# A change to a kernel

A Trainium2 kernel in Tile for eight cores. Each change is traced through the code before it is run; then its result is given, and at the end why.

## The inputs

From the reference program:

~~~python
D_MODEL = 1024
BATCH = 1
SEQ = 512
DEPTH = 2
N_MIXERS = 2
Q_BLOCK = 128
NORM_EPS = 1e-6
FOX_HEADS = 16
FOX_HEAD_DIM = D_MODEL // FOX_HEADS
FOX_WIDTH = FOX_HEADS * FOX_HEAD_DIM
MLA_HEADS = 16
MLA_NOPE_DIM = 64
MLA_ROPE_DIM = 32
MLA_V_DIM = 64
MLA_Q_RANK = 384
MLA_KV_RANK = 256
ROPE_BASE = 10000.0
D_FF = 2816
CONV_WIDTH = 3
N_FOX_LAYERS = (DEPTH + 1) // 2
N_MLA_LAYERS = DEPTH // 2
kernel_name = 'hybrid_fox_mla_convffn_adaln'
_drawn_inputs = setup_float32
def setup_float32(seed: int = 0) -> dict:
    key = jax.random.key(0)
    ks = jax.random.split(key, 20)
    D = D_MODEL
    nrm = jax.random.normal
    f32 = jnp.float32
    x = nrm(ks[0], (BATCH, SEQ, D), f32)
    c = nrm(ks[1], (BATCH, D), f32)
    ada_w = nrm(ks[2], (DEPTH, 2, D, 3 * D), f32) * D ** -0.5
    ada_b = 0.02 * nrm(ks[3], (DEPTH, 2, 3 * D), f32)
    fox_w_in = nrm(ks[4], (N_FOX_LAYERS, D, 3 * FOX_WIDTH + FOX_HEADS), f32) * D ** -0.5
    fox_w_in = fox_w_in.at[..., 3 * FOX_WIDTH:].multiply(0.1)
    fox_b_f = jnp.linspace(2.0, 6.0, FOX_HEADS, dtype=f32)[None, :] + 0.1 * nrm(ks[5], (N_FOX_LAYERS, FOX_HEADS), f32)
    fox_w_o = nrm(ks[6], (N_FOX_LAYERS, FOX_WIDTH, D), f32) * FOX_WIDTH ** -0.5
    mla_w_a = nrm(ks[7], (N_MLA_LAYERS, D, MLA_Q_RANK + MLA_KV_RANK + MLA_ROPE_DIM), f32) * D ** -0.5
    mla_g_q = 1.0 + 0.02 * nrm(ks[8], (N_MLA_LAYERS, MLA_Q_RANK), f32)
    mla_g_kv = 1.0 + 0.02 * nrm(ks[9], (N_MLA_LAYERS, MLA_KV_RANK), f32)
    mla_w_uq = nrm(ks[10], (N_MLA_LAYERS, MLA_Q_RANK, MLA_HEADS * (MLA_NOPE_DIM + MLA_ROPE_DIM)), f32) * MLA_Q_RANK ** -0.5
    mla_w_ukv = nrm(ks[11], (N_MLA_LAYERS, MLA_KV_RANK, MLA_HEADS * (MLA_NOPE_DIM + MLA_V_DIM)), f32) * MLA_KV_RANK ** -0.5
    mla_w_o = nrm(ks[12], (N_MLA_LAYERS, MLA_HEADS * MLA_V_DIM, D), f32) * (MLA_HEADS * MLA_V_DIM) ** -0.5
    ffn_w_in = nrm(ks[13], (DEPTH, D, 2 * D_FF), f32) * D ** -0.5
    ffn_conv_w = nrm(ks[14], (DEPTH, CONV_WIDTH, 2 * D_FF), f32) * CONV_WIDTH ** -0.5
    ffn_conv_b = 0.02 * nrm(ks[15], (DEPTH, 2 * D_FF), f32)
    ffn_w_out = nrm(ks[16], (DEPTH, D_FF, D), f32) * D_FF ** -0.5
    final_g = 1.0 + 0.02 * nrm(ks[17], (D,), f32)
    return {'x': x, 'c': c, 'ada_w': ada_w, 'ada_b': ada_b,
            'fox_w_in': fox_w_in, 'fox_b_f': fox_b_f, 'fox_w_o': fox_w_o,
            'mla_w_a': mla_w_a, 'mla_g_q': mla_g_q, 'mla_g_kv': mla_g_kv,
            'mla_w_uq': mla_w_uq, 'mla_w_ukv': mla_w_ukv, 'mla_w_o': mla_w_o,
            'ffn_w_in': ffn_w_in, 'ffn_conv_w': ffn_conv_w, 'ffn_conv_b': ffn_conv_b,
            'ffn_w_out': ffn_w_out, 'final_g': final_g}
def setup_float32(seed=0):
    import zlib
    import numpy as np
    out = dict(_drawn_inputs(seed))
    spreads = {}
    factors = {'mla_g_q': 8.0, 'mla_g_kv': 8.0, 'ffn_conv_b': 3.645, 'final_g': 2.886}
    for name, (base, spread) in spreads.items():
        noise = np.random.default_rng([zlib.crc32(name.encode()), seed]).standard_normal(out[name].shape)
        drawn = base * np.exp(spread * noise) if base else spread * noise
        out[name] = jnp.asarray(drawn.astype(out[name].dtype))
    for name, factor in factors.items():
        out[name] = (out[name] * factor).astype(out[name].dtype)
    return out
def setup_inputs():
    return {k: jnp.asarray(v).astype(jnp.bfloat16) for k, v in setup_float32(0).items()}
~~~

## The kernel

This version passes the check below. Parts that the changes do not touch are left out, as marked.

~~~python
import numpy as np
import ml_dtypes
from concourse import mybir
import concourse.bass as bass
BF = mybir.dt.bfloat16
F32 = mybir.dt.float32
H = mybir.dt.float16
AF = mybir.ActivationFunctionType
ALU = mybir.AluOpType
AXX = mybir.AxisListType.X
G = [list(range(8))]
D, S, NK = 1024, 512, 8
T = 256
NCH = S // T
EPS = 1e-6
NEG = -1e30
FFW = [128, 128, 96]
def input_shard_spec():
    ax = ("core_a", "core_b", "hbm")
    return {
        "ada_w": (None, None, None, ax),
        "ffn_w_out": (None, ax, None),
        "mla_w_uq": (None, None, ax),
        "mla_w_ukv": (None, None, ax),
        "fox_w_o": (None, None, ax),
        "mla_w_o": (None, None, ax),
        "final_g": (ax,),
    }
def _consts():
    k = np.arange(128)
    ident = np.eye(128, dtype=np.float32)
    maskq = np.where(k[:, None] >= k[None, :], 0.0, NEG).astype(np.float32)
    maskk = maskq.T.copy()
    tri = np.ones((128, 512), np.float32)
    tri[:, :128] = (k[:, None] <= k[None, :]).astype(np.float32)
    pos = np.arange(S, dtype=np.float32)
    inv = np.float32(10000.0) ** (-np.arange(0, 32, 2, dtype=np.float32) / np.float32(32))
    ang = (pos[:, None] * inv[None, :]).astype(np.float32)
    cos, sin = np.cos(ang).T.astype(np.float32), np.sin(ang).T.astype(np.float32)
    cos2 = np.concatenate([cos, cos], 0)
    sin2 = np.concatenate([-sin, sin], 0)
    qtab = np.concatenate([np.ones((64, S), np.float32), cos2, sin2], 0)
    ktab = np.concatenate([cos2, sin2], 0).T.reshape(4, 128, 64).transpose(1, 0, 2).reshape(128, 256)
    small = np.concatenate([maskq, maskk, tri], 1)
    rope = np.concatenate([qtab, ktab], 1)
    return ident, ident.astype(ml_dtypes.bfloat16), small.astype(ml_dtypes.bfloat16), rope
PIN = ("Pool",)
def _pin(tc, begin, engines):
    dep = mybir.DependencyInfo(mybir.DependencyClass.NoSync, mybir.DependencyReason.DATA)
    last = {}
    for i in list(tc.nc.cur_bb.bb.instructions)[begin:]:
        e = str(i.engine).split(".")[-1]
        if e not in engines:
            continue
        if e in last:
            tc.add_manual_dep(i, last[e].name, dep, reason="traced order")
        last[e] = i
def _interleave(streams):
    clock = 0.0
    ready = [0.0] * len(streams)
    done = [0] * len(streams)
    live = list(range(len(streams)))
    while live:
        best = None
        for i in live:
            if i > 0 and (i - 1) in live and done[i - 1] <= done[i]:
                continue
            k = (max(ready[i], clock), i)
            if best is None or k < best:
                best = k
        i = best[1]
        try:
            d, lat = next(streams[i])
        except StopIteration:
            live.remove(i)
            continue
        done[i] += 1
        clock = max(clock, ready[i]) + d
        ready[i] = clock + lat
def kernel(tc, ins, outs):
    nc = tc.nc
    out = outs[0]
    pe, dve, act, pool, sp = nc.tensor, nc.vector, nc.scalar, nc.gpsimd, nc.sync
    c_id, c_idb, c_small, c_rope = _consts()
    d_id = nc.inline_tensor(c_id, name="cst_id")
    d_idb = nc.inline_tensor(c_idb, name="cst_idb")
    d_small = nc.inline_tensor(c_small, name="cst_small")
    d_rope = nc.inline_tensor(c_rope, name="cst_rope")
    pid = sp.partition_id()
    pidv = dve.partition_id()
    DEP = mybir.DependencyInfo(mybir.DependencyClass.Sync, mybir.DependencyReason.DATA)
    from contextlib import ExitStack
    with ExitStack() as es:
        P = es.enter_context(tc.sbuf_pool(name="persist", bufs=1))
        W = es.enter_context(tc.sbuf_pool(name="work", bufs=2))
        PS = es.enter_context(tc.psum_pool(name="ps", bufs=8))
        def sb(shape, dt, name):
            return P.tile(shape, dt, name=name)
        def sh(shape, dt, name, tag):
            return P.tile(shape, dt, name=name, tag=tag)
        def wk(shape, dt, name, bufs=2):
            return W.tile(shape, dt, name=name, tag=name, bufs=bufs)
        def ps(shape, dt=F32, name="acc"):
            return PS.tile(shape, dt, name=name, tag="acc")
        flight = []
        def ld(dst, src, gate=None, depth=5):
            i = sp.dma_start(out=dst, in_=src)
            if gate is not None:
                tc.add_manual_dep(i.ins, gate.ins.name, DEP, reason="bulk load after this")
            if len(flight) >= depth and depth:
                tc.add_manual_dep(i.ins, flight[-depth].ins.name, DEP, reason="bounded loads in flight")
            flight.append(i)
# ... lines 113 to 115 left out
        def load_ada(i, f):
            adaw[i] = sb([128, 8, 384], BF, f"adaw{i}")
            v = ins["ada_w"][i // 2, i % 2].rearrange("(p k) m -> p k m", k=8)
            for k in range(0, 8, 4):
                f(adaw[i][:, k:k + 4, :], v[:, k:k + 4, :])
        plain = lambda d, s_: sp.dma_start(out=d, in_=s_)
        ident_b = sb([128, 128], BF, "ident_b")
        act.dma_start(out=ident_b[:], in_=d_idb[:, :])
        load_ada(0, plain)
        xtok = sh([128, 4, D], BF, "xtok", "slotA")
# ... lines 126 to 132 left out
        adab_r = sb([96, 128], BF, "adab_r")
        act.dma_start(out=adab_r[:], in_=ins["ada_b"].rearrange("l s (g p) -> (l s g) p", p=128))
        bfb = sb([128, 2], BF, "bfb")
        wqkv = sb([128, 8, 386], BF, "wqkv")
        wo = [sb([128, 8, 128], BF, f"wo{i}") for i in range(2)]
        wfi = [sb([128, 8, 704], BF, "wfi0"), None]
# ... lines 139 to 165 left out
        def load_ffn(l):
            v = ins["ffn_w_in"][l].rearrange("(k p) m -> p k m", p=128)
            for k in range(0, 8, 2):
                for g in range(2):
                    ld(wfi[l][:, k:k + 2, 352 * g:352 * g + 352], v[:, k:k + 2, bass.ds(pid * 352 + 2816 * g, 352)])
            v = ins["ffn_w_out"][l]
            for j in range(3):
                w = FFW[j]
                ld(wfo[l][0:w, j, :], v[128 * j:128 * j + w, :])
        def load_conv():
            cwv = ins["ffn_conv_w"].rearrange("l t (g c) -> (l t g) c", g=2)
            cbv = ins["ffn_conv_b"].rearrange("l (g c) -> (l g) c", g=2)
            for j, w in enumerate(FFW):
                ld(cwr[12 * j:12 * j + 12, 0:w], cwv[:, bass.ds(pid * 352 + 128 * j, w)])
                ld(cwr[36 + 4 * j:40 + 4 * j, 0:w], cbv[:, bass.ds(pid * 352 + 128 * j, w)])
# ... lines 181 to 192 left out
            for k in (0, 4):
                ld(wo[1][:, k:k + 4, :], v[:, k:k + 4, :])
        ident_h = sb([128, 128], H, "ident_h")
        dve.tensor_copy(ident_h[:], ident)
        ones_b = sb([128, 1], H, "ones_b")
        pool.memset(ones_b[:], 1.0)
        inv_d = sb([16, 1], BF, "inv_d")
        pool.memset(inv_d[:], 1.0 / D)
        Lt = early[:, 4096:5120].rearrange("p (t x m) -> p t x m", t=4, x=2)
        pool.memset(early[:, 4096:5120], 0.0)
        qh = [[sb([128, S], H, f"q{l}{h}") for h in range(2)] for l in range(2)]
        kh = [[sb([128, S], H, f"k{l}{h}") for h in range(2)] for l in range(2)]
        for h in range(2):
            pool.memset(qh[0][h][64:128, :], 0.0)
            pool.memset(kh[0][h][64:128, :], 0.0)
            pool.memset(qh[0][h][64:65, :], 1.0)
            pool.memset(qh[0][h][96:97, :], 1.0)
        vau = [sb([128, 4, 2, 66], H, f"vau{l}") for l in range(2)]
        for l in range(2):
            pool.memset(vau[l][:, :, :, 64:65], 1.0)
        U = [sb([128, 6, T + 2], H, f"u{c}") for c in range(NCH)]
        recv = {}
        recv["mod", 0] = sb([128, 8, 3], F32, "r_mod0")
        recv["mod", 1] = sb([128, 8, 9], F32, "r_mod1")
        for c in range(NCH):
            for nm in ("o0", "p0", "x1"):
                recv[nm, c] = sb([128, 8, T], H, f"r_{nm}{c}")
            recv["o1", c] = recv["x2", c] = recv["o0", c]
            recv["p1", c] = recv["p0", c]
            recv["x3", c] = recv["y", c] = recv["x1", c]
            for nm in ("s1", "s2", "s3", "sy"):
                recv[nm, c] = sb([8, T], H, f"r_{nm}{c}")
            recv["c", c] = sb([128, 8, T // 128 * 80], H, f"r_c{c}")
        alias = ("o1", "x2", "p1", "x3", "y")
        keys = list(recv)
        cc = es.enter_context(tc.collective(replica_groups=G, shared_outs=[recv[k][:] for k in keys if k[0] not in alias], sems=len(keys)))
        semof = {k: cc.sems[i] for i, k in enumerate(keys)}
        def bcast(key, dst, src, **kw):
            inc = cc.remote_dma_broadcast_einops(dst, src, remote_sem=semof[key], **kw)
            cc.wait_inc(semof[key], inc, acquire=[recv[key][:]])
        cs = sb([128, 8], H, "cs")
        cth = sb([128, 8], F32, "cth")
        act.activation(cth[:], cT[:], AF.Tanh, scale=0.5)
        chf = sb([128, 8], F32, "chf")
        dve.tensor_scalar(chf[:], cT[:], 0.5, None, ALU.mult)
        dve.scalar_tensor_tensor(cs[:], cth[:], 1.0, chf[:], ALU.add, ALU.mult)
        adab = sb([128, 96], F32, "adab")
        mods = [sb([128, 24], F32, f"mods{i}") for i in range(4)]
        modh = [sb([128, 8], H, f"modh{i}") for i in range(4)]
        own = [sb([128, 3], F32, f"own{i}") for i in range(4)]
        def ada_mm(i, snd, o):
            mp = ps([128, 3], F32, "mp")
            for m in range(3):
                for k in range(8):
                    pe.matmul(mp[:, m:m + 1], lhsT=adaw[i][:, k, 128 * m:128 * m + 128], rhs=cs[:, k:k + 1], start=(k == 0), stop=(k == 7))
            return dve.tensor_copy(snd[:, o:o + 3], mp[:])
        def ada_recv(i, src):
            v = mods[i][:].rearrange("p (r m) -> p r m", r=8)
            dve.tensor_tensor(v, src, adab[:, 24 * i:24 * i + 24].rearrange("p (r m) -> p r m", r=8), ALU.add)
            dve.tensor_copy(modh[i][:], mods[i][:, 0:8])
            dve.tensor_scalar(mods[i][:, 8:16], mods[i][:, 8:16], 1.0, None, ALU.add)
            dve.tensor_copy(own[i][:], mods[i][:].rearrange("p (j k) -> p j k", k=8)[:, :, bass.ds(pidv, 1)].rearrange("p j o -> p (j o)"))
        snd0 = sb([128, 3], F32, "modsnd0")
        g0 = ada_mm(0, snd0, 0)
        bcast(("mod", 0), recv["mod", 0][:], snd0[:], repeat="R p f -> S p R f")
        load_fox(g0)
        for i in (1, 2, 3):
            load_ada(i, ld)
        load_conv()
# ... lines 262 to 265 left out
        dve.tensor_copy(adab[:], abp[:])
        I32 = mybir.dt.int32
        def rsqrt(v, n):
            y = wk([128, 8], F32, "rsy", 6)
            t = wk([128, 8], F32, "rst", 6)
            y, t = y[:, 0:n], t[:, 0:n]
            dve.tensor_scalar(y.bitcast(I32), v.bitcast(I32), -0.5, 1597463007.0, ALU.mult, ALU.add)
            for _ in range(2):
                dve.scalar_tensor_tensor(t, y, 0.5, y, ALU.mult, ALU.mult)
                dve.tensor_tensor(t, t, v, ALU.mult)
                dve.scalar_tensor_tensor(y, t, 1.5, y, ALU.subtract, ALU.mult)
            return y
        def rcols(src, n):
            nt = T // 128
            p = ps([128, nt], F32, "rc")
            for t in range(nt):
                pe.matmul(p[:, t:t + 1], lhsT=src[0:n, 128 * t:128 * t + 128], rhs=inv_d[0:n, :], start=True, stop=True)
            v = wk([128, nt], F32, "rcv", 4)
            dve.tensor_scalar(v[:], p[:], EPS, None, ALU.add)
            return rsqrt(v[:], nt)
        def rbcast(r, dst, n=T):
            p = ps([128, n], F32, "rb")
            for t in range(n // 128):
                pe.matmul(p[:, 128 * t:128 * t + 128], lhsT=r[:, t:t + 1].to_broadcast([128, 128]), rhs=ident_f[:], start=True, stop=True)
            act.copy(dst, p[:])
        xT = sb([128, S], F32, "xT")
        ss0 = sb([128, 4], F32, "ss0")
        hT = early[:, 0:4096].rearrange("p (k s) -> p k s", k=8)
        xo = sb([128, 4, 128], BF, "xo")
        pts = [ps([128, 2, S], BF, "xtp") for _ in range(4)]
        for t in range(4):
            if t % 2 == 0:
                j = wk([128, D], BF, "junk", 1)
                act.activation(j[:], xtok[:, t, :], AF.Square, accum_out=ss0[:, t:t + 1])
            else:
                j = wk([128, D], BF, "junk2", 1)
                dve.scalar_tensor_tensor(j[:], xtok[:, t, :], 1.0, xtok[:, t, :], ALU.mult, ALU.mult, accum_out=ss0[:, t:t + 1])
            for k in range(8):
                pe.transpose(pts[k // 2][:, k % 2, 128 * t:128 * t + 128], xtok[:, t, 128 * k:128 * k + 128], ident)
        ada_recv(0, recv["mod", 0][:])
        for k in range(8):
            src, dst = pts[k // 2][:, k % 2, :], hT[:, k, :]
            if k % 2 == 0:
                dve.tensor_scalar(dst, src, mods[0][:, 8 + k:9 + k], None, ALU.mult)
            else:
                act.activation(dst, src, AF.Copy, scale=mods[0][:, 8 + k:9 + k])
        v0 = sb([128, 4], F32, "v0")
        dve.tensor_scalar(v0[:], ss0[:], 1.0 / D, EPS, ALU.mult, ALU.add)
        r0 = rsqrt(v0[:], 4)
        R0 = sb([128, S], F32, "R0")
        pb = ps([128, 132], F32, "shb")
        for j in range(2):
            for k in range(8):
                pe.matmul(pb[:, 130 + j:131 + j], lhsT=wqkv[:, k, 128 * j:128 * j + 128], rhs=modh[0][:, k:k + 1], start=(k == 0), stop=(k == 7))
        for k in range(8):
            pe.matmul(pb[:, 0:130], lhsT=modh[0][:, k:k + 1].to_broadcast([128, 128]), rhs=wqkv[:, k, 256:386], start=(k == 0), stop=(k == 7))
        bqk = sb([128, 2], F32, "bqk")
        dve.tensor_scalar(bqk[:, 0:1], pb[:, 130:131], 0.125, None, ALU.mult)
        dve.tensor_copy(bqk[:, 1:2], pb[:, 131:132])
        bv = sb([128, 130], F32, "bv")
        dve.tensor_copy(bv[:, 0:128], pb[:, 0:128])
        dve.tensor_tensor(bv[:, 128:130], pb[:, 128:130], bfb[:], ALU.add)
        fx = sb([128, 4, 2], F32, "fx")
        pvs = [ps([128, 130], F32, "v") for _ in range(4)]
        for k in range(8):
            for t in range(4):
                pe.matmul(pvs[t][:], lhsT=hT[:, k, 128 * t:128 * t + 128], rhs=wqkv[:, k, 256:386], start=(k == 0), stop=(k == 7))
        for t in range(4):
            dve.scalar_tensor_tensor(fx[:, t, :], pvs[t][:, 128:130], r0[:, t:t + 1], bv[:, 128:130], ALU.mult, ALU.add)
        rbcast(r0, R0[:], S)
        ab = sb([128, 4, 2], F32, "ab")
        dve.scalar_tensor_tensor(ab[:], fx[:], -1.0, fx[:], ALU.mult, ALU.max)
        ex = sb([128, 4, 2], F32, "ex")
        act.activation(ex[:], ab[:], AF.Exp, scale=-1.0)
        lnt = sb([128, 4, 2], F32, "lnt")
        act.activation(lnt[:], ex[:], AF.Ln, bias=1.0)
        warm = sb([128, 1], F32, "warm")
        act.activation(warm[:], lnt[:, 0, 0:1], AF.Exp)
        nlf = sb([128, 4, 2], F32, "nlf")
        dve.scalar_tensor_tensor(nlf[:], fx[:], 0.0, lnt[:], ALU.min, ALU.subtract)
        for d in range(2):
            hi = Lt[:, :, 0, :].rearrange("p t (h d c) -> p t h d c", h=2, d=2)[:, :, :, d, 0]
            lo = Lt[:, :, 1, :].rearrange("p t (h d c) -> p t h d c", h=2, d=2)[:, :, :, d, 0]
            dve.tensor_scalar(hi, nlf[:], -1.0, None, ALU.mult)
            dve.scalar_tensor_tensor(lo, nlf[:], -1.0, hi, ALU.mult, ALU.subtract)
        pqk = []
        for j in range(2):
            p = ps([128, S], F32, "qk")
            for k in range(8):
                pe.matmul(p[:], lhsT=wqkv[:, k, 128 * j:128 * j + 128], rhs=hT[:, k, :], start=(k == 0), stop=(k == 7))
            pqk.append(p)
        for c in range(NCH):
            cs_, ce = c * T, (c + 1) * T
            for j, dstt, sc in ((0, qh[0], 0.125), (1, kh[0], 1.0)):
                tmp = wk([128, T], F32, "f32t", 4)
                dve.tensor_tensor(tmp[:], pqk[j][:, cs_:ce], R0[:, cs_:ce], ALU.mult)
                act.activation(dstt[0][0:64, cs_:ce], tmp[0:64, :], AF.Identity, bias=bqk[0:64, j:j + 1], scale=sc)
                dve.tensor_scalar(dstt[1][0:64, cs_:ce], tmp[64:128, :], sc, bqk[64:128, j:j + 1], ALU.mult, ALU.add)
            for t in range(2 * c, 2 * c + 2):
                dve.scalar_tensor_tensor(vau[0][:, t, :, 0:64], pvs[t][:, 0:128].rearrange("p (h d) -> p h d", h=2), r0[:, t:t + 1], bv[:, 0:128].rearrange("p (h d) -> p h d", h=2), ALU.mult, ALU.add)
        for c in range(NCH):
            cs_, ce = c * T, (c + 1) * T
            pc = ps([128, T], F32, "cum")
            nk = ce // 128
            for i in range(nk):
                for x in range(2):
                    o = max(0, 128 * i - cs_)
                    rhs = tri[:, 0:T - o] if 128 * i >= cs_ else tri[:, 128:128 + T]
                    pe.matmul(pc[:, o:T], lhsT=Lt[:, i, x, :], rhs=rhs, start=(i == 0 and x == 0), stop=(i == nk - 1 and x == 1))
            for h in range(2):
# ... lines 376 to 382 left out
        def attention(l, c, key):
            cs_, ce = c * T, (c + 1) * T
            qts = list(range(cs_ // 128, ce // 128))
            nk = ce // 128
            oT = wk([128, T], H, "oT")
            negm = wk([128, 2, T // 128], BF, "negm")
            for h in range(2):
                for qi, qt in enumerate(qts):
                    n = (qt + 1) * 128
                    p = ps([128, 512], F32, "S")
                    pe.matmul(p[:, 0:n], lhsT=qh[l][h][:, 128 * qt:128 * qt + 128], rhs=kh[l][h][:, 0:n], start=True, stop=False)
                    pe.matmul(p[:, n - 128:n], lhsT=ident, rhs=maskq, start=False, stop=True)
                    dve.tensor_reduce(negm[:, h, qi:qi + 1], p[:, 0:n], AXX, ALU.max, negate=True)
                yield (0.4 + 0.3 * c, 0.3)
            yield (0.0, 0.5)
            pTs = []
            for h in range(2):
                pT = wk([128, 4, T], H, f"pT{h}")
                pTs.append(pT)
                for i0 in range(0, nk, 2):
                    st = ps([128, 2, T], F32, "ST")
                    for i in (i0, i0 + 1):
                        lo = max(0, 128 * i - cs_)
                        pe.matmul(st[:, i - i0, lo:T], lhsT=kh[l][h][:, 128 * i:128 * i + 128], rhs=qh[l][h][:, cs_ + lo:ce], start=True, stop=False)
                        for qi, qt in enumerate(qts):
                            if qt < i:
                                continue
                            dst = st[:, i - i0, 128 * qi:128 * qi + 128]
                            pe.matmul(dst, lhsT=negm[:, h, qi:qi + 1].to_broadcast([128, 128]), rhs=ident, start=False, stop=(qt != i and qt == qts[-1]))
                            if qt == i:
                                pe.matmul(dst, lhsT=ident, rhs=maskk, start=False, stop=(qt == qts[-1]))
                    lo0, lo1 = max(0, 128 * i0 - cs_), max(0, 128 * (i0 + 1) - cs_)
                    if lo0 == lo1:
                        act.activation(pT[:, i0:i0 + 2, lo0:T], st[:, :, lo0:T], AF.Exp)
                    else:
                        act.activation(pT[:, i0, lo0:T], st[:, 0, lo0:T], AF.Exp)
                        act.activation(pT[:, i0 + 1, lo1:T], st[:, 1, lo1:T], AF.Exp)
                yield (0.6 + 0.6 * c, 0.2)
            yield (0.0, 0.4)
            pt = ps([128, T], H, "oTp")
            for qi, qt in enumerate(qts):
                av = ps([128, 2, 66], F32, "av")
                for h in range(2):
                    for i in range(qt + 1):
                        pe.matmul(av[:, h, 0:65], lhsT=pTs[h][:, i, 128 * qi:128 * qi + 128], rhs=vau[l][:, i, h, 0:65], start=(i == 0), stop=(i == qt))
                rec = wk([128, 2], F32, "rec", 4)
                dve.reciprocal(rec[:], av[:, :, 64])
                oq = wk([128, 128], H, "oq", 4)
                act.activation(oq[:, 0:64], av[:, 0, 0:64], AF.Copy, scale=rec[:, 0:1])
                dve.tensor_scalar(oq[:, 64:128], av[:, 1, 0:64], rec[:, 1:2], None, ALU.mult)
                if qi == 0:
                    first = oq
            yield (0.4 + 0.3 * c, 0.8)
            for qi, q_ in enumerate((first, oq)):
                pe.transpose(pt[:, 128 * qi:128 * qi + 128], q_[:], ident_h[:])
            dve.tensor_copy(oT[:], pt[:])
            bcast((key, c), recv[key, c][:], oT[:], repeat="R p f -> S p R f")
            yield (0.1, 3.2)
        def update(p, gate, c):
            dve.scalar_tensor_tensor(xT[:, c * T:(c + 1) * T], p[:], gate, xT[:, c * T:(c + 1) * T], ALU.mult, ALU.add)
        def send_x(c, scale, key, skey):
            xc = xT[:, c * T:(c + 1) * T]
            xs = wk([128, T], H, "xs")
            dve.tensor_scalar(xs[:], xc, scale, None, ALU.mult)
            bcast((key, c), recv[key, c][:], xs[:], repeat="R p f -> S p R f")
            sq = wk([128, T], H, "sq")
            act.activation(sq[:], xc, AF.Square)
            p = ps([1, T], F32, "ssp")
            pe.matmul(p[:], lhsT=ones_b[:], rhs=sq[:], start=True, stop=True)
            ssb = wk([1, T], H, "ssb")
            dve.tensor_copy(ssb[:], p[:])
            bcast((skey, c), recv[skey, c][:], ssb[:], repeat="R p f -> S (R p) f")
        def attn_out(l, c, sub, scale, key, skey):
            p = ps([128, T], F32, "wo")
            ok = recv[f"o{l}", c]
            for k in range(8):
                pe.matmul(p[:], lhsT=wo[l][:, k, :], rhs=ok[:, k, :], start=(k == 0), stop=(k == 7))
            update(p, own[sub][:, 2:3], c)
            yield (1.0, 0.6)
            send_x(c, scale, key, skey)
            yield (0.1, 3.2)
        def get_R(skey, c):
            R = wk([128, T], F32, "R", 3)
            rbcast(rcols(recv[skey, c], 8), R[:])
            return R
        cw = sb([128, 48], F32, "cw")
        bu = [sb([128, 3, 2], F32, f"bu{l}") for l in range(2)]
        bt = [sb([128, 3, 2], F32, f"bt{l}") for l in range(2)]
        hbt = [sb([128, 3], F32, f"hbt{l}") for l in range(2)]
        nbu = [sb([128, 6, 1], H, f"nbu{l}") for l in range(2)]
        dg = [sb([128, 3, 3, 2, 128], BF, f"dg{l}") for l in range(2)]
        def conv_diag(l):
            for j in range(3):
                w = FFW[j]
                for t in range(3):
                    for g in range(2):
                        ci = 12 * j + l * 6 + t * 2 + g
                        if (t + g) % 2:
                            act.activation(dg[l][0:w, j, t, g, 0:w], ident[0:w, 0:w], AF.Copy, scale=cw[0:w, ci:ci + 1])
                        else:
                            dve.tensor_scalar(dg[l][0:w, j, t, g, 0:w], ident[0:w, 0:w], cw[0:w, ci:ci + 1], None, ALU.mult)
        def conv_prep():
            cwp = ps([128, 48], BF, "cwp")
            pe.transpose(cwp[:], cwr[:], ident[0:48, 0:48])
            dve.tensor_copy(cw[:], cwp[:])
            for v in (cw[:, 0:36].rearrange("p (j x g) -> p j x g", j=3, g=2)[:, :, :, 1],
                      cw[:, 36:48].rearrange("p (j x g) -> p j x g", j=3, g=2)[:, :, :, 1]):
                dve.tensor_scalar(v, v, 0.5, None, ALU.mult)
        def ffn_bias(l):
            sub = 2 * l + 1
            p = ps([128, 6], F32, "bias")
            for j in range(3):
                w = FFW[j]
                for g in range(2):
                    off = 352 * g + 128 * j
                    for k in range(8):
                        pe.matmul(p[0:w, 2 * j + g:2 * j + g + 1], lhsT=wfi[l][:, k, off:off + w], rhs=modh[sub][:, k:k + 1], start=(k == 0), stop=(k == 7))
            dve.memset(bu[l][:], 0.0)
            dve.tensor_copy(bu[l][:, 0:2, :], p[:, 0:4].rearrange("p (j g) -> p j g", g=2))
            dve.tensor_copy(bu[l][0:96, 2, :], p[0:96, 4:6])
            dve.tensor_scalar(nbu[l][:], bu[l][:].rearrange("p j (g o) -> p (j g) o", o=1), -1.0, None, ALU.mult)
            tap = cw[:, 0:36].rearrange("p (j l t g) -> p l t j g", j=3, l=2, t=3)
            s = wk([128, 3, 2], F32, "s3")
            dve.tensor_tensor(s[:], tap[:, l, 0], tap[:, l, 1], ALU.add)
            dve.tensor_tensor(s[:], s[:], tap[:, l, 2], ALU.add)
            dve.tensor_tensor(s[:], s[:], bu[l][:], ALU.mult)
            dve.tensor_tensor(bt[l][:], s[:], cw[:, 36:48].rearrange("p (j l g) -> p l j g", j=3, l=2)[:, l], ALU.add)
            dve.tensor_scalar(hbt[l][:], bt[l][:, :, 0], 0.5, None, ALU.mult)
        def ffn(l, c):
# ... lines 512 to 517 left out
            def w_in(j):
                w = FFW[j]
                p = ps([128, 2, T], F32, "ffi")
                pins.append(p)
                for g in range(2):
                    off = 352 * g + 128 * j
                    for k in range(8):
                        pe.matmul(p[0:w, g, :], lhsT=wfi[l][:, k, off:off + w], rhs=xk[:, k, :], start=(k == 0), stop=(k == 7))
            def evac(j, R):
                w, m0 = FFW[j], 2 * j
                if c > 0:
                    dve.tensor_copy(u[0:w, m0:m0 + 2, 0:2], U[c - 1][0:w, m0:m0 + 2, T:T + 2])
                dve.tensor_tensor(u[0:w, m0:m0 + 2, 2:T + 2], pins[j][0:w], R[0:w, :].unsqueeze(1).to_broadcast([w, 2, T]), ALU.mult)
# ... lines 531 to 558 left out
            R = get_R(f"s{2 * l + 1}", c)
# ... lines 560 to 579 left out
            yield (0.9, 4.0)
        def ffn_sum(l, c, scale, key, skey):
            p = ps([128, T], F32, "sum")
            for k in range(8):
                pe.matmul(p[:], lhsT=ident, rhs=recv[f"p{l}", c][:, k, :], start=(k == 0), stop=(k == 7))
            update(p, own[2 * l + 1][:, 2:3], c)
            yield (1.05, 0.6)
            send_x(c, scale, key, skey)
            yield (0.1, 3.0)
        nt = T // 128
        wuq = sb([128, 3, 2, 128], H, "wuq")
        wuk = sb([128, 2, 128], H, "wuk")
        wuv = sb([128, 2, 128], H, "wuv")
        bAr = sb([128, 112], F32, "bAr")
        gc = sb([128, 5], F32, "gc")
        krt = [sb([128, nt, 128], H, f"krt{c}") for c in range(NCH)]
        for c in range(NCH):
            pool.memset(krt[c][:], 0.0)
        def mla_prep():
            pg = ps([128, 5], BF, "gT")
            pe.transpose(pg[:], gqk[:], ident[0:5, 0:5])
            dve.tensor_copy(gc[:], pg[:])
            for b in range(3):
                src = uq_r[:, b, :].rearrange("p (h e) -> p h e", h=2)
                dve.tensor_scalar(wuq[:, b, :, 0:96], src, gc[:, b:b + 1], None, ALU.mult)
                dve.tensor_copy(wuq[:, b, :, 96:112], wuq[:, b, :, 80:96])
                dve.tensor_copy(wuq[:, b, :, 112:128], wuq[:, b, :, 64:80])
            for b in range(2):
                src = ukv_r[:, b, :].rearrange("p (h e) -> p h e", h=2)
                dve.tensor_scalar(wuk[:, b, :].rearrange("p (h e) -> p h e", h=2), src[:, :, 0:64], gc[:, 3 + b:4 + b], None, ALU.mult)
                dve.tensor_scalar(wuv[:, b, :].rearrange("p (h e) -> p h e", h=2), src[:, :, 64:128], gc[:, 3 + b:4 + b], None, ALU.mult)
            p = ps([128, 112], F32, "biasA")
            for k in range(8):
                pe.matmul(p[:], lhsT=modh[2][:, k:k + 1].to_broadcast([128, 128]), rhs=wa_f[:, k, :], start=(k == 0), stop=(k == 7))
            dve.tensor_copy(bAr[:], p[:])
        def mla_a(c):
            cs_, ce = c * T, (c + 1) * T
            xk = recv["x2", c]
            p = ps([128, nt, 112], F32, "mla_a")
            for t in range(nt):
                for k in range(8):
                    pe.matmul(p[:, t, :], lhsT=xk[:, k, 128 * t:128 * t + 128], rhs=wa_f[:, k, :], start=(k == 0), stop=(k == 7))
            r = rcols(recv["s2", c], 8)
            ac = wk([128, nt, 80], H, "ac")
            ar = wk([128, nt, 32], F32, "ar")
            for t in range(nt):
                dve.scalar_tensor_tensor(ac[:, t, :], p[:, t, 0:80], r[:, t:t + 1], bAr[:, 0:80], ALU.mult, ALU.add)
            bcast(("c", c), recv["c", c][:], ac[:].rearrange("p t f -> p (t f)"), repeat="R p f -> S p R f")
            for t in range(nt):
                dve.scalar_tensor_tensor(ar[:, t, :], p[:, t, 80:112], r[:, t:t + 1], bAr[:, 80:112], ALU.mult, ALU.add)
            kt = ktab[:, c * nt:(c + 1) * nt, :]
            t1 = wk([128, nt, 32], F32, "kr1")
            t2 = wk([128, nt, 32], F32, "kr2")
            dve.tensor_tensor(t1[:], ar[:], kt[:, :, 0:32], ALU.mult)
            dve.tensor_tensor(t2[:, :, 0:16], ar[:, :, 16:32], kt[:, :, 32:48], ALU.mult)
            dve.tensor_tensor(t2[:, :, 16:32], ar[:, :, 0:16], kt[:, :, 48:64], ALU.mult)
            for d in range(2):
                dve.tensor_tensor(krt[c][:, :, 64 + 32 * d:96 + 32 * d], t1[:], t2[:], ALU.add)
            yield (1.2, 1.3)
            pk = ps([128, T], H, "krp")
            for t in range(nt):
                pe.transpose(pk[:, 128 * t:128 * t + 128], krt[c][:, t, :], ident_h[:])
            for h in range(2):
                act.copy(kh[1][h][64:128, cs_:ce], pk[64:128, :])
            yield (0.1, 1.5)
        def mla_norm(c):
            rc = recv["c", c]
            ss = wk([128, 2, nt], F32, "ssc")
            js = wk([128, 640], H, "jsq", 1)
            src = [[rc[:, :, 80 * t:80 * t + 48], rc[:, :, 80 * t + 48:80 * t + 80]] for t in range(nt)]
            for t in range(nt):
                act.activation(js[:, 0:384].rearrange("p (r f) -> p r f", r=8), src[t][0], AF.Square, accum_out=ss[:, 0, t:t + 1])
                dve.scalar_tensor_tensor(js[:, 384:640].rearrange("p (r f) -> p r f", r=8), src[t][1], 1.0, src[t][1], ALU.mult, ALU.mult, accum_out=ss[:, 1, t:t + 1])
            v = wk([128, 2, nt], F32, "vc")
            dve.tensor_scalar(v[:, 0, :], ss[:, 0, :], 1.0 / 384, EPS, ALU.mult, ALU.add)
            dve.tensor_scalar(v[:, 1, :], ss[:, 1, :], 1.0 / 256, EPS, ALU.mult, ALU.add)
            r = rsqrt(v[:].rearrange("p a t -> p (a t)"), 2 * nt)
            pq = ps([128, 3, T], H, "cqT")
            pk = ps([128, 2, T], H, "ckvT")
            for t in range(nt):
                cn = wk([128, 640], H, "cn")
                dve.tensor_scalar(cn[:, 384:640].rearrange("p (r f) -> p r f", r=8), src[t][1], r[:, nt + t:nt + t + 1], None, ALU.mult)
                dve.tensor_scalar(cn[:, 0:384].rearrange("p (r f) -> p r f", r=8), src[t][0], r[:, t:t + 1], 96 ** -0.5, ALU.mult, ALU.mult)
                for b in range(2):
                    pe.transpose(pk[:, b, 128 * t:128 * t + 128], cn[:, 384 + 128 * b:512 + 128 * b], ident_h[:])
                for b in range(3):
                    pe.transpose(pq[:, b, 128 * t:128 * t + 128], cn[:, 128 * b:128 * b + 128], ident_h[:])
            cT_ = wk([128, 5, T], H, "cT")
            dve.tensor_copy(cT_[:, 3:5, :], pk[:])
            act.copy(cT_[:, 0:3, :], pq[:])
            return cT_
        def mla_proj(c):
            cs_, ce = c * T, (c + 1) * T
# ... lines 673 to 678 left out
            for h in range(2):
                for b in range(3):
                    pe.matmul(pq[:, h, :], lhsT=wuq[:, b, h, :], rhs=ct[:, b, :], start=(b == 0), stop=(b == 2))
            pv = ps([128, nt, 128], F32, "uv")
            for t in range(nt):
                for b in range(2):
                    pe.matmul(pv[:, t, :], lhsT=ct[:, 3 + b, 128 * t:128 * t + 128], rhs=wuv[:, b, :], start=(b == 0), stop=(b == 1))
            for h in range(2):
                act.copy(kh[1][h][0:64, cs_:ce], pk[64 * h:64 * h + 64, :])
            for h in range(2):
                dve.tensor_tensor(qh[1][h][:, cs_:ce], pq[:, h, :], qtab[:, cs_:ce], ALU.mult)
            act.copy(vau[1][:, c * nt:(c + 1) * nt, :, 0:64], pv[:].rearrange("p t (h d) -> p t h d", h=2))
            yield (1.2, 0.8)
        def output(c):
            ov = out[0].rearrange("(t p) d -> p t d", p=128)
            r = rcols(recv["sy", c], 8)
            for t in range(nt):
                p = ps([128, 8, 128], H, "ot")
                for k in range(8):
                    pe.transpose(p[:, k, :], recv["y", c][:, k, 128 * t:128 * t + 128], ident_h[:])
                o = wk([128, D], BF, "osb")
                pf = p[:].rearrange("p k f -> p (k f)")
                act.activation(o[:, 0:512], pf[:, 0:512], AF.Copy, scale=r[:, t:t + 1])
                dve.tensor_scalar(o[:, 512:1024], pf[:, 512:1024], r[:, t:t + 1], None, ALU.mult)
                sp.dma_start(out=ov[:, c * nt + t, :], in_=o[:])
            yield (1.0, 1.0)
        def stream(c):
            yield from attention(0, c, "o0")
            if c == 0:
                conv_prep()
                conv_diag(0)
                ffn_bias(0)
                yield (1.3, 0.0)
            yield from attn_out(0, c, 0, own[1][:, 1:2], "x1", "s1")
            if c == 0:
                mla_prep()
                yield (1.0, 0.0)
            yield from ffn(0, c)
            yield from ffn_sum(0, c, own[2][:, 1:2], "x2", "s2")
            yield from mla_a(c)
            yield from mla_proj(c)
            if c == 0:
                conv_diag(1)
                ffn_bias(1)
                yield (1.0, 0.0)
            yield from attention(1, c, "o1")
            yield from attn_out(1, c, 2, own[3][:, 1:2], "x3", "s3")
            yield from ffn(1, c)
            yield from ffn_sum(1, c, fg[:], "y", "sy")
            yield from output(c)
        snd1 = sb([128, 9], F32, "modsnd1")
        for i in (1, 2, 3):
            ada_mm(i, snd1, 3 * i - 3)
        bcast(("mod", 1), recv["mod", 1][:], snd1[:], repeat="R p f -> S p R f")
        for i in (1, 2, 3):
            ada_recv(i, recv["mod", 1][:, :, 3 * i - 3:3 * i])
        wfi[1] = sh([128, 8, 704], BF, "wfi1", "slotB")
        wfo[1] = sh([128, 3, D], BF, "wfo1", "slotA")
        load_ffn(1)
        ld(fg[:], ins["final_g"][:].unsqueeze(1))
        begin = len(tc.nc.cur_bb.bb.instructions)
        _interleave([stream(c) for c in range(NCH)])
        _pin(tc, begin, PIN)
~~~

## The check

Each version is built for the chip and then run in the instruction-level simulator with its race detector on. The run must end, and the outputs must be finite and agree with the reference within bounds. A version can fail by a data race, a semaphore race, a deadlock, NaN or inf, wrong values, a read of memory that it has not written, or a refusal by the build. The simulator fills memory that was never written with NaN and refuses most reads of bytes that still belong to an earlier tile. Tile gives a tile its slot at its first write; tiles of one tag take their slots in the order in which the code first writes them, while other ready work may be reordered; a deadlock over slots is found when the kernel is built.

## Change 1, to the kernel above

~~~diff
--- before.py
+++ after.py
@@ -44,7 +44,7 @@
     small = np.concatenate([maskq, maskk, tri], 1)
     rope = np.concatenate([qtab, ktab], 1)
     return ident, ident.astype(ml_dtypes.bfloat16), small.astype(ml_dtypes.bfloat16), rope
-PIN = ("Pool",)
+PIN = ("Pool", "PE")
 def _pin(tc, begin, engines):
     dep = mybir.DependencyInfo(mybir.DependencyClass.NoSync, mybir.DependencyReason.DATA)
     last = {}
@@ -55,7 +55,7 @@
         if e in last:
             tc.add_manual_dep(i, last[e].name, dep, reason="traced order")
         last[e] = i
-def _interleave(streams):
+def _interleave(streams, fill):
     clock = 0.0
     ready = [0.0] * len(streams)
     done = [0] * len(streams)
@@ -69,6 +69,8 @@
             if best is None or k < best:
                 best = k
         i = best[1]
+        if best[0] > clock:
+            fill(best[0] - clock)
         try:
             d, lat = next(streams[i])
         except StopIteration:
@@ -86,6 +88,10 @@
     d_idb = nc.inline_tensor(c_idb, name="cst_idb")
     d_small = nc.inline_tensor(c_small, name="cst_small")
     d_rope = nc.inline_tensor(c_rope, name="cst_rope")
+    c_inv = np.full((10, 1), 256.0 / D, np.float32)
+    c_inv[8, 0] = np.float32(256.0 * EPS).astype(ml_dtypes.bfloat16)
+    c_inv[9, 0] = np.float32(256.0 * EPS) - c_inv[8, 0]
+    d_inv = nc.inline_tensor(c_inv.astype(ml_dtypes.bfloat16), name="cst_inv")
     pid = sp.partition_id()
     pidv = dve.partition_id()
     DEP = mybir.DependencyInfo(mybir.DependencyClass.Sync, mybir.DependencyReason.DATA)
@@ -93,7 +99,8 @@
     with ExitStack() as es:
         P = es.enter_context(tc.sbuf_pool(name="persist", bufs=1))
         W = es.enter_context(tc.sbuf_pool(name="work", bufs=2))
-        PS = es.enter_context(tc.psum_pool(name="ps", bufs=8))
+        PS = es.enter_context(tc.psum_pool(name="ps", bufs=7))
+        PF = es.enter_context(tc.psum_pool(name="psf", bufs=1))
         def sb(shape, dt, name):
             return P.tile(shape, dt, name=name)
         def sh(shape, dt, name, tag):
@@ -102,6 +109,13 @@
             return W.tile(shape, dt, name=name, tag=name, bufs=bufs)
         def ps(shape, dt=F32, name="acc"):
             return PS.tile(shape, dt, name=name, tag="acc")
+        zer = sb([128, 512], BF, "zer")
+        dve.memset(zer[:], 0.0)
+        pfill = PF.tile([128, 512], F32, name="pfill")
+        begin = len(tc.nc.cur_bb.bb.instructions)
+        def fill(gap, duty=0.55):
+            for _ in range(int(gap * duty / 0.24 + 0.5)):
+                pe.matmul(pfill[:], lhsT=zer[:, 0:128], rhs=zer[:], start=True, stop=True)
         flight = []
         def ld(dst, src, gate=None, depth=5):
             i = sp.dma_start(out=dst, in_=src)
@@ -196,8 +210,8 @@
         dve.tensor_copy(ident_h[:], ident)
         ones_b = sb([128, 1], H, "ones_b")
         pool.memset(ones_b[:], 1.0)
-        inv_d = sb([16, 1], BF, "inv_d")
-        pool.memset(inv_d[:], 1.0 / D)
+        inv_d = sb([10, 1], BF, "inv_d")
+        act.dma_start(out=inv_d[:], in_=d_inv[:, :])
         Lt = early[:, 4096:5120].rearrange("p (t x m) -> p t x m", t=4, x=2)
         pool.memset(early[:, 4096:5120], 0.0)
         qh = [[sb([128, S], H, f"q{l}{h}") for h in range(2)] for l in range(2)]
@@ -211,7 +225,7 @@
         for l in range(2):
             pool.memset(vau[l][:, :, :, 64:65], 1.0)
         U = [sb([128, 6, T + 2], H, f"u{c}") for c in range(NCH)]
-        recv = {}
+        recv, stat = {}, {}
         recv["mod", 0] = sb([128, 8, 3], F32, "r_mod0")
         recv["mod", 1] = sb([128, 8, 9], F32, "r_mod1")
         for c in range(NCH):
@@ -221,7 +235,9 @@
             recv["p1", c] = recv["p0", c]
             recv["x3", c] = recv["y", c] = recv["x1", c]
             for nm in ("s1", "s2", "s3", "sy"):
-                recv[nm, c] = sb([8, T], H, f"r_{nm}{c}")
+                stat[nm, c] = sb([10, T], H, f"r_{nm}{c}")
+                pool.memset(stat[nm, c][:], 1.0)
+                recv[nm, c] = stat[nm, c][0:8, :]
             recv["c", c] = sb([128, 8, T // 128 * 80], H, f"r_c{c}")
         alias = ("o1", "x2", "p1", "x3", "y")
         keys = list(recv)
@@ -252,6 +268,7 @@
             dve.tensor_copy(modh[i][:], mods[i][:, 0:8])
             dve.tensor_scalar(mods[i][:, 8:16], mods[i][:, 8:16], 1.0, None, ALU.add)
             dve.tensor_copy(own[i][:], mods[i][:].rearrange("p (j k) -> p j k", k=8)[:, :, bass.ds(pidv, 1)].rearrange("p j o -> p (j o)"))
+        fill(4.0, 1.0)
         snd0 = sb([128, 3], F32, "modsnd0")
         g0 = ada_mm(0, snd0, 0)
         bcast(("mod", 0), recv["mod", 0][:], snd0[:], repeat="R p f -> S p R f")
@@ -269,20 +286,18 @@
             y = wk([128, 8], F32, "rsy", 6)
             t = wk([128, 8], F32, "rst", 6)
             y, t = y[:, 0:n], t[:, 0:n]
-            dve.tensor_scalar(y.bitcast(I32), v.bitcast(I32), -0.5, 1597463007.0, ALU.mult, ALU.add)
-            for _ in range(2):
-                dve.scalar_tensor_tensor(t, y, 0.5, y, ALU.mult, ALU.mult)
-                dve.tensor_tensor(t, t, v, ALU.mult)
-                dve.scalar_tensor_tensor(y, t, 1.5, y, ALU.subtract, ALU.mult)
+            dve.tensor_scalar(y.bitcast(I32), v[:].bitcast(I32), -0.5, 1597463007.0, ALU.mult, ALU.add)
+            for i, b in enumerate((3.0, 12.0)):
+                for j in range(n):
+                    dve.scalar_tensor_tensor(t[:, j:j + 1], y[:, j:j + 1], v[:, j:j + 1], y[:, j:j + 1], ALU.mult, ALU.mult)
+                dve.scalar_tensor_tensor(y, t, b, y, ALU.subtract, ALU.mult)
             return y
-        def rcols(src, n):
+        def rcols(src):
             nt = T // 128
             p = ps([128, nt], F32, "rc")
             for t in range(nt):
-                pe.matmul(p[:, t:t + 1], lhsT=src[0:n, 128 * t:128 * t + 128], rhs=inv_d[0:n, :], start=True, stop=True)
-            v = wk([128, nt], F32, "rcv", 4)
-            dve.tensor_scalar(v[:], p[:], EPS, None, ALU.add)
-            return rsqrt(v[:], nt)
+                pe.matmul(p[:, t:t + 1], lhsT=src[:, 128 * t:128 * t + 128], rhs=inv_d[:], start=True, stop=True)
+            return rsqrt(p, nt)
         def rbcast(r, dst, n=T):
             p = ps([128, n], F32, "rb")
             for t in range(n // 128):
@@ -310,8 +325,8 @@
             else:
                 act.activation(dst, src, AF.Copy, scale=mods[0][:, 8 + k:9 + k])
         v0 = sb([128, 4], F32, "v0")
-        dve.tensor_scalar(v0[:], ss0[:], 1.0 / D, EPS, ALU.mult, ALU.add)
-        r0 = rsqrt(v0[:], 4)
+        dve.tensor_scalar(v0[:], ss0[:], 256.0 / D, 256 * EPS, ALU.mult, ALU.add)
+        r0 = rsqrt(v0, 4)
         R0 = sb([128, S], F32, "R0")
         pb = ps([128, 132], F32, "shb")
         for j in range(2):
@@ -326,10 +341,11 @@
         dve.tensor_copy(bv[:, 0:128], pb[:, 0:128])
         dve.tensor_tensor(bv[:, 128:130], pb[:, 128:130], bfb[:], ALU.add)
         fx = sb([128, 4, 2], F32, "fx")
-        pvs = [ps([128, 130], F32, "v") for _ in range(4)]
+        pv2 = [ps([128, 2, 130], F32, "v") for _ in range(2)]
+        pvs = [pv2[t // 2][:, t % 2, :] for t in range(4)]
         for k in range(8):
             for t in range(4):
-                pe.matmul(pvs[t][:], lhsT=hT[:, k, 128 * t:128 * t + 128], rhs=wqkv[:, k, 256:386], start=(k == 0), stop=(k == 7))
+                pe.matmul(pvs[t], lhsT=hT[:, k, 128 * t:128 * t + 128], rhs=wqkv[:, k, 256:386], start=(k == 0 and t % 2 == 0), stop=(k == 7 and t % 2 == 1), skip_group_check=True)
         for t in range(4):
             dve.scalar_tensor_tensor(fx[:, t, :], pvs[t][:, 128:130], r0[:, t:t + 1], bv[:, 128:130], ALU.mult, ALU.add)
         rbcast(r0, R0[:], S)
@@ -463,7 +479,7 @@
             yield (0.1, 3.2)
         def get_R(skey, c):
             R = wk([128, T], F32, "R", 3)
-            rbcast(rcols(recv[skey, c], 8), R[:])
+            rbcast(rcols(stat[skey, c]), R[:])
             return R
         cw = sb([128, 48], F32, "cw")
         bu = [sb([128, 3, 2], F32, f"bu{l}") for l in range(2)]
@@ -619,7 +635,7 @@
             for t in range(nt):
                 for k in range(8):
                     pe.matmul(p[:, t, :], lhsT=xk[:, k, 128 * t:128 * t + 128], rhs=wa_f[:, k, :], start=(k == 0), stop=(k == 7))
-            r = rcols(recv["s2", c], 8)
+            r = rcols(stat["s2", c])
             ac = wk([128, nt, 80], H, "ac")
             ar = wk([128, nt, 32], F32, "ar")
             for t in range(nt):
@@ -644,16 +660,16 @@
             yield (0.1, 1.5)
         def mla_norm(c):
             rc = recv["c", c]
-            ss = wk([128, 2, nt], F32, "ssc")
+            ss = wk([128, 2 * nt], F32, "ssc")
             js = wk([128, 640], H, "jsq", 1)
             src = [[rc[:, :, 80 * t:80 * t + 48], rc[:, :, 80 * t + 48:80 * t + 80]] for t in range(nt)]
             for t in range(nt):
-                act.activation(js[:, 0:384].rearrange("p (r f) -> p r f", r=8), src[t][0], AF.Square, accum_out=ss[:, 0, t:t + 1])
-                dve.scalar_tensor_tensor(js[:, 384:640].rearrange("p (r f) -> p r f", r=8), src[t][1], 1.0, src[t][1], ALU.mult, ALU.mult, accum_out=ss[:, 1, t:t + 1])
-            v = wk([128, 2, nt], F32, "vc")
-            dve.tensor_scalar(v[:, 0, :], ss[:, 0, :], 1.0 / 384, EPS, ALU.mult, ALU.add)
-            dve.tensor_scalar(v[:, 1, :], ss[:, 1, :], 1.0 / 256, EPS, ALU.mult, ALU.add)
-            r = rsqrt(v[:].rearrange("p a t -> p (a t)"), 2 * nt)
+                act.activation(js[:, 0:384].rearrange("p (r f) -> p r f", r=8), src[t][0], AF.Square, accum_out=ss[:, t:t + 1])
+                dve.scalar_tensor_tensor(js[:, 384:640].rearrange("p (r f) -> p r f", r=8), src[t][1], 1.0, src[t][1], ALU.mult, ALU.mult, accum_out=ss[:, nt + t:nt + t + 1])
+            v = wk([128, 2 * nt], F32, "vc")
+            dve.tensor_scalar(v[:, 0:nt], ss[:, 0:nt], 256.0 / 384, 256 * EPS, ALU.mult, ALU.add)
+            dve.tensor_scalar(v[:, nt:2 * nt], ss[:, nt:2 * nt], 1.0, 256 * EPS, ALU.mult, ALU.add)
+            r = rsqrt(v, 2 * nt)
             pq = ps([128, 3, T], H, "cqT")
             pk = ps([128, 2, T], H, "ckvT")
             for t in range(nt):
@@ -691,7 +707,7 @@
             yield (1.2, 0.8)
         def output(c):
             ov = out[0].rearrange("(t p) d -> p t d", p=128)
-            r = rcols(recv["sy", c], 8)
+            r = rcols(stat["sy", c])
             for t in range(nt):
                 p = ps([128, 8, 128], H, "ot")
                 for k in range(8):
@@ -705,10 +721,16 @@
         def stream(c):
             yield from attention(0, c, "o0")
             if c == 0:
+                for i in (1, 2, 3):
+                    ada_mm(i, snd1, 3 * i - 3)
+                bcast(("mod", 1), recv["mod", 1][:], snd1[:], repeat="R p f -> S p R f")
                 conv_prep()
                 conv_diag(0)
+                yield (1.5, 3.0)
+                for i in (1, 2, 3):
+                    ada_recv(i, recv["mod", 1][:, :, 3 * i - 3:3 * i])
                 ffn_bias(0)
-                yield (1.3, 0.0)
+                yield (2.1, 0.0)
             yield from attn_out(0, c, 0, own[1][:, 1:2], "x1", "s1")
             if c == 0:
                 mla_prep()
@@ -727,15 +749,9 @@
             yield from ffn_sum(1, c, fg[:], "y", "sy")
             yield from output(c)
         snd1 = sb([128, 9], F32, "modsnd1")
-        for i in (1, 2, 3):
-            ada_mm(i, snd1, 3 * i - 3)
-        bcast(("mod", 1), recv["mod", 1][:], snd1[:], repeat="R p f -> S p R f")
-        for i in (1, 2, 3):
-            ada_recv(i, recv["mod", 1][:, :, 3 * i - 3:3 * i])
         wfi[1] = sh([128, 8, 704], BF, "wfi1", "slotB")
         wfo[1] = sh([128, 3, D], BF, "wfo1", "slotA")
         load_ffn(1)
         ld(fg[:], ins["final_g"][:].unsqueeze(1))
-        begin = len(tc.nc.cur_bb.bb.instructions)
-        _interleave([stream(c) for c in range(NCH)])
+        _interleave([stream(c) for c in range(NCH)], fill)
         _pin(tc, begin, PIN)
~~~

### Trace

**Step 1. The hunks, in order.**
- `PIN` gains "PE", and `begin` moves to the top, so all later Pool and PE instructions are chained in traced order.
- `_interleave` gets `fill`, called on gaps.
- `c_inv` [10,1] goes to DRAM, and `inv_d` becomes [10,1] by an ACT DMA.
- PSUM: `PS` has 7 buffers, and the new pool `PF` has 1. New tiles: `zer`, `pfill`.
- `stat` [10,T] replaces the `s1`, `s2`, `s3`, `sy` buffers, and `recv` holds rows 0:8.
- `fill(4.0, 1.0)` comes before `ada_mm(0)`.
- `rsqrt` and `rcols` are rewritten, and `v0` is scaled by 256.
- `pvs` become halves of two tiles with shared start flags.
- `mla_norm` flattens `ss` and `v`.
- The ada work for 1..3 moves into stream 0 with one more `yield`, and the old yield becomes (2.1, 0.0).

**Step 2. PSUM space and `fill`.** 7 + 1 banks make 8. `pfill` is 512 fp32, 2 KiB, one bank. `zer` is memset before any fill. `fill(4.0, 1.0)` gives int(17.17) = 17 matmuls, each with `start=True`, and nothing reads the result. They share the PE queue, and the Trainium skill's PSUM page says matmul writes land in issue order. No other engine touches that bank.

**Step 3. `rsqrt` arithmetic.** Does the result still equal 1/sqrt(v)? The input is V = 256v and the seed is y0 ≈ V^-½. First pass: t = V·y0², y = (t − 3)·y0 = −2·y1, where y1 is the Newton value. Second pass: t = 4V·y1², y = (t − 12)(−2·y1) = 8·y1(3 − V·y1²) = 16·y2. As y2 = 1/(16·sqrt(v)), the result is 1/sqrt(v). The constants 3 and 12 close it.

**Step 4. Operands of `rsqrt`.** `rsqrt(p, nt)` passes a PSUM tile. `v[:, j:j+1]` is then a pointer scalar in PSUM, with `y` twice from SBUF. The PSUM page says that pointer scalars do not count towards the one PSUM tensor input. The int32 view is 4-byte aligned. Widths: n = 2 for `rcols`, 4 for `v0`, 4 for `mla_norm`; all fit [128,8].

**Step 5. `rcols` with ten rows.** Rows 0..7 weigh 256/1024 = 0.25 and give 256·mean. Rows 8 and 9 hold 256·EPS as a bf16 head and remainder, and `stat` holds 1.0 there. `pool.memset(stat[nm, c][:], 1.0)` writes all ten rows before `tc.collective` is entered. The receive acquires rows 0:8 through `recv[key][:]`, and the matmul reads `stat` itself, overlapping both writers. `inv_d` is loaded whole. The keys and the semaphore count are unchanged.

**Step 6. `pvs` in two banks.** [128,2,130] fp32 is 1040 bytes, one bank. At k=0: t=0 starts and clears bank A; t=1, without start, finds clear bits and overwrites; t=2 and t=3 do the same in bank B. At k=3 all four add. At k=7, t=1 and t=3 stop. The PE chain keeps t=0 ahead of t=1. This is the first of the two idioms which the PSUM page allows, with disjoint columns.

**Step 7. `mla_norm`.** `ss` columns 0..1 hold the q sums and 2..3 the kv sums. Scales 256/384 and 256/256 match, and `r[:, nt + t]` keeps its meaning.

**Step 8. Moved ada work.** Could stream 1 read `own[1]` before `ada_recv(1)` is traced? `attention` yields 2+1+2+1+1+1 = 8 times. Stream 0's call 9 broadcasts, call 10 runs `ada_recv` and `ffn_bias`. Stream 1's call 9 uses `own[0]`, written earlier. Its call 10 uses `own[1]` and needs `done[0]` > 9, hence 10. That dependency is kept.

**Step 9. Another cross-stream dependency.** `evac` for c=1 reads `U[c - 1][0:w, m0:m0 + 2, T:T + 2]`, which `ffn(0,0)` must write first. Stream 0's `ffn` now starts at call 14 (9, 10 ada; 11, 12 `attn_out`; 13 `mla_prep`). Stream 1's starts at call 11. The count guard asks only `done[0]` ≥ 11 there, so the order rests on the clock, which can be run by hand.

Attention, written as (clock, ready): s0#1 (0.4, 0.7); s1#1 (1.1, 1.4); s0#2 (1.5, 1.8); s1#2 (2.2, 2.5); s0#3 (2.2, 2.7); s1#3 (2.5, 3.0); s0#4 (3.3, 3.5); s1#4 (4.5, 4.7); s0#5 (5.1, 5.3); s1#5 (6.3, 6.5); s0#6 (6.3, 6.7); s1#6 (6.5, 6.9); s0#7 (7.1, 7.9); s1#7 (7.8, 8.6); s0#8 (8.0, 11.2); s1#8 (8.7, 11.9).

After that:
- s0#9, `yield (1.5, 3.0)`: starts at 11.2, clock 12.7, ready 15.7.
- s1#9, `attn_out` update: clock 13.7, ready 14.3. Now 9 ≤ 9 blocks stream 1.
- s0#10, `yield (2.1, 0.0)`: starts at 15.7, clock 17.8.
- Tie at 17.8, index 0 wins: s0#11, clock 18.8, ready 19.4.
- s1#10, `send_x`: clock 18.9, ready 22.1.
- s0#12, `send_x`: starts at 19.4, clock 19.5, ready 22.7.

Next choice: stream 1 has key 22.1 with `done` 12 > 10, and stream 0 has 22.7. Stream 1 goes first, so call 11, the first segment of `ffn(0,1)`, is traced before `mla_prep` and before any of `ffn(0,0)`.

**Step 10. Was it so before?** With the old single (1.3, 0.0): s0#9 ends at 12.5, s0#10 at 13.5, s1#9 at 14.5, s0#11 gives ready 17.8, s1#10 gives ready 18.4. Stream 0 took `mla_prep` at 17.8 and by ties went on into `ffn(0,0)`. The inversion is new, and comes from the extra yield and its 3.0 latency.

**Step 11. What the inverted segment reads.** `R = get_R(...)` and calls of `evac` belong to `ffn`; the yields between them are partly left out. If `evac(0, R)` falls in the first segment, it copies `U[0]` columns 256 and 257. `U` is only allocated by `sb`; no printed memset covers it, and the printed writer of those columns is `evac` in stream 0, traced later. Tile then sees a write after a read, and nothing makes the copy wait for data. If a yield comes before `evac`, stream 1 still carries a lead, so a later segment may meet the same fault, or may not.

**Step 12. Slots and Pool order.** With PE chained and 7 slots, the printed preamble holds at most `pts` 4, `pb` 1, `pv2` 2, exactly 7, and `pts` drain through `hT` without later PE work. `ffn`'s own peak is partly left out. The Pool broadcasts have the same order on all cores.

**Step 13. Weighing.** The arithmetic, flags and operand rules hold. The scheduling order does not: `ffn(0,1)` is traced ahead of `ffn(0,0)`, on which it depends through `U[0]`. The forecast is a read of never-written `U[0]` columns, met first at the copy in `evac`. The remaining doubt is where the unprinted yields stand.

Verdict before the run: it reads memory that it has not written, or goes out of bounds (chance of passing: 17 in 100).

### Result

The version read memory that it had not written, or went out of bounds.

~~~text
concourse.bass_interp.WorkerFailure: Worker process crashed during simulation: 1 (exit code 1), 2 (exit code 1), 3 (exit code 1), 4 (exit code 1), 5 (exit code 1), 6 (exit code 1), 7 (exit code 1), 8 (exit code 1)
Worker 1 raised RuntimeError: Attempt to read data for sbuf tensor u0_172 (id: 42) accessed memory that's uninitialized
(The other workers' errors are in this exception's `raised`, and on stderr.)
~~~

## Trying a fix

Steps 9 to 11 found this fault. The uninitialized `u0_172` on Worker 1 is `U[0]`, read by `evac` of `ffn(0, 1)` ahead of `ffn(0, 0)`. Stream 1 needs matching yields, so that the count guard orders both layers' `ffn` segments whatever the clock says.

~~~diff
--- before.py
+++ after.py
@@ -736,4 +736,7 @@
                 mla_prep()
                 yield (1.0, 0.0)
+            else:
+                for _ in range(3):
+                    yield (0.0, 0.0)
             yield from ffn(0, c)
             yield from ffn_sum(0, c, own[2][:, 1:2], "x2", "s2")
@@ -744,4 +747,6 @@
                 ffn_bias(1)
                 yield (1.0, 0.0)
+            else:
+                yield (0.0, 0.0)
             yield from attention(1, c, "o1")
             yield from attn_out(1, c, 2, own[3][:, 1:2], "x3", "s3")
~~~

Both streams now reach `ffn` of layer 0 at call 14, and the guard lets stream 1 make it only after stream 0 has. The second `else` does the same for layer 1. No data moves and no tile is added. The new traced order could still overfill the 7 chained PSUM slots inside the partly unprinted `ffn`, or show a fault that the crash hid; both seem less likely than a pass. Chance of passing: 77 in 100.

The patched version passed the check.

The run confirms that the patched version passes the check; it was not run on a chip. The patch cures the order: the added yields pair like segments under the count guard, and both stream 1's `attn_out(0, 1)` and the moved ada work stay where change 1 put them. It gives up stream 1's freedom to run ahead at these points. The pairing assumes that the number of unprinted yields in `ffn`, and for layer 1 also in `mla_proj`, does not depend on `c`. The second hunk, for layer 1, was not run alone.

## Why change 1 failed

The rule that decides the case is that the producer must be traced before its reader, since Tile makes a read wait only for writes already traced. The traced order follows from the code of `_interleave` and the yields. Before the change the counts were unlike too, and only the timings protected these lines, with stream 0 at 17.8 and stream 1 at 18.4.

A run on a chip would go wrong too: the code orders the copy before the write, so stale bytes enter the convolution.

The trace in hindsight. Step 9 decided it: rerun by hand, its clock and ready values hold, including 22.1 against 22.7, and so does step 10's contrast with the passing kernel. Step 11 left open whether `evac` is reached in stream 1 before stream 0 writes, because the yields in `ffn` are left out; the message settles that some such read came first. Step 12 left the PSUM peak in `ffn` open for the same reason; the patched version's pass, with the same 7-buffer pool, settles it for its own traced order, since a deadlock over slots is found when the kernel is built. That pass also supports steps 2 to 7, whose arithmetic, flags and operands it kept. Step 8's count still holds in the patched version, because the three empty yields come after `attn_out(0, 1)`.

To carry over. When a yield is added to, removed from or retimed in one of several streams interleaved by segment counts and a clock, recount which segments the guard now pairs. Where the guard alone does not put a buffer's writer in one stream ahead of its reader in another, run the clock by hand up to that buffer.
